# A change to a kernel

A Trainium2 kernel in Tile. Each change is traced through the code before it is run; then its result is given, and at the end why.

## The reference

~~~python
import jax, jax.numpy as jnp
from jax import lax
import numpy as np
D_MODEL = 2048
BATCH = 1
SEQ = 512
DEPTH = 1
CHUNK = 64
N_META = 16
HEAD_DIM = 128
D_ATTN = D_MODEL // 2
ATTN_HEADS = D_ATTN // HEAD_DIM
POOL_WINDOWS = (2, 4, 8, 16)
N_POOL_GROUPS = len(POOL_WINDOWS)
D_POOL = D_MODEL // 2
POOL_GROUP_DIM = D_POOL // N_POOL_GROUPS
D_FF = 11 * D_MODEL // 4
CONV_WIDTH = 3
Q_BLOCK = 128
EPS = 1e-6
SPLIT_SIZES = (D_ATTN, D_ATTN, D_ATTN, ATTN_HEADS, D_POOL, D_MODEL, D_MODEL)
SPLIT_IDX = tuple(int(i) for i in np.cumsum(SPLIT_SIZES)[:-1])
D_IN = sum(SPLIT_SIZES)
F_OFF = 3 * D_ATTN
kernel_name = 'hybrid_fox_pool_convffn'
def rmsnorm(x, g):
    xf = x.astype(jnp.float32)
    y = xf * lax.rsqrt(jnp.mean(xf * xf, axis=-1, keepdims=True) + EPS)
    return (y * g.astype(jnp.float32)).astype(x.dtype)
def forgetting_attention(q, k, v, logf):
    B, L, H, Dh = q.shape
    n_blocks = -(-L // Q_BLOCK)
    Lp = n_blocks * Q_BLOCK
    pad = ((0, 0), (0, Lp - L), (0, 0), (0, 0))
    q = jnp.pad(q, pad)
    k = jnp.pad(k, pad)
    v = jnp.pad(v, pad)
    logf = jnp.pad(logf, ((0, 0), (0, Lp - L), (0, 0)))
    c = jnp.cumsum(logf, axis=1)
    c = jnp.transpose(c, (0, 2, 1))
    scale = HEAD_DIM ** -0.5
    pos = jnp.arange(Lp)
    outs = []
    for i in range(n_blocks):
        q0, q1 = i * Q_BLOCK, (i + 1) * Q_BLOCK
        qb = q[:, q0:q1]
        kb = k[:, :q1]
        vb = v[:, :q1]
        s = jnp.einsum('bqhd,bkhd->bhqk', qb, kb).astype(jnp.float32) * scale
        bias = c[:, :, q0:q1, None] - c[:, :, None, :q1]
        mask = pos[q0:q1, None] >= pos[None, :q1]
        s = jnp.where(mask[None, None], s + bias, -jnp.inf)
        p = jax.nn.softmax(s, axis=-1).astype(vb.dtype)
        outs.append(jnp.einsum('bhqk,bkhd->bqhd', p, vb))
    o = jnp.concatenate(outs, axis=1)[:, :L]
    return o.reshape(B, L, H * Dh)
def multiscale_pool(u, pool_w, pool_scale):
    B, L, _ = u.shape
    uf = u.astype(jnp.float32).reshape(B, L, N_POOL_GROUPS, POOL_GROUP_DIM)
    csum = jnp.cumsum(uf, axis=1)
    pos = jnp.arange(L)
    outs = []
    for g, w in enumerate(POOL_WINDOWS):
        cg = csum[:, :, g]
        prev = jnp.pad(cg[:, :L - w], ((0, 0), (w, 0), (0, 0)))
        cnt = jnp.minimum(pos + 1, w).astype(jnp.float32)[None, :, None]
        outs.append((cg - prev) / cnt - uf[:, :, g])
    d = jnp.stack(outs, axis=2).astype(u.dtype)
    y = jnp.einsum('blgc,gcd->blgd', d, pool_w).reshape(B, L, D_POOL)
    return y * pool_scale
def mixer_block(h, w_in, b_in, w_attn_o, pool_w, pool_scale, w_pool_o, w_out):
    B, L, _ = h.shape
    z = h @ w_in + b_in
    q, k, v, f_logit, u, g_attn, g_pool = jnp.split(z, SPLIT_IDX, axis=-1)
    q = q.reshape(B, L, ATTN_HEADS, HEAD_DIM)
    k = k.reshape(B, L, ATTN_HEADS, HEAD_DIM)
    v = v.reshape(B, L, ATTN_HEADS, HEAD_DIM)
    logf = jax.nn.log_sigmoid(f_logit.astype(jnp.float32))
    attn = forgetting_attention(q, k, v, logf)
    pool = multiscale_pool(u, pool_w, pool_scale)
    m = jax.nn.sigmoid(g_attn) * (attn @ w_attn_o) + jax.nn.sigmoid(g_pool) * (pool @ w_pool_o)
    return m @ w_out
def causal_dwconv(a, conv_w, conv_b):
    L = a.shape[1]
    ap = jnp.pad(a, ((0, 0), (CONV_WIDTH - 1, 0), (0, 0)))
    out = conv_b
    for j in range(CONV_WIDTH):
        out = out + ap[:, j:j + L] * conv_w[j]
    return out
def conv_ffn(h, w_up, conv_w, conv_b, w_down):
    a = causal_dwconv(h @ w_up, conv_w, conv_b)
    gate, val = jnp.split(a, 2, axis=-1)
    return (jax.nn.gelu(gate, approximate=True) * val) @ w_down
def setup_inputs(seed: int = 0) -> dict:
    key = jax.random.key(seed)
    ks = jax.random.split(key, 18)
    f32 = jnp.float32
    nrm = lambda k, shape, s: jax.random.normal(k, shape, f32) * s
    gain = lambda k, n: jnp.ones((DEPTH, n), f32) + nrm(k, (DEPTH, n), 0.02)
    b_in = nrm(ks[4], (DEPTH, D_IN), 0.02)
    f_bias = jax.random.uniform(ks[5], (DEPTH, ATTN_HEADS), f32, 1.0, 5.0)
    b_in = b_in.at[:, F_OFF:F_OFF + ATTN_HEADS].add(f_bias)
    return {
        'x': nrm(ks[0], (BATCH, SEQ, D_MODEL), 1.0),
        'meta_tokens': nrm(ks[1], (N_META, D_MODEL), 1.0),
        'mix_pre_g': gain(ks[2], D_MODEL),
        'w_in': nrm(ks[3], (DEPTH, D_MODEL, D_IN), D_MODEL ** -0.5),
        'b_in': b_in,
        'w_attn_o': nrm(ks[6], (DEPTH, D_ATTN, D_MODEL), D_ATTN ** -0.5),
        'pool_w': nrm(ks[7], (DEPTH, N_POOL_GROUPS, POOL_GROUP_DIM, POOL_GROUP_DIM), POOL_GROUP_DIM ** -0.5),
        'pool_scale': jnp.ones((DEPTH, D_POOL), f32) + nrm(ks[8], (DEPTH, D_POOL), 0.1),
        'w_pool_o': nrm(ks[9], (DEPTH, D_POOL, D_MODEL), D_POOL ** -0.5),
        'w_out': nrm(ks[10], (DEPTH, D_MODEL, D_MODEL), D_MODEL ** -0.5),
        'mix_post_g': gain(ks[11], D_MODEL),
        'ffn_pre_g': gain(ks[12], D_MODEL),
        'w_ffn_up': nrm(ks[13], (DEPTH, D_MODEL, 2 * D_FF), D_MODEL ** -0.5),
        'ffn_conv_w': nrm(ks[14], (DEPTH, CONV_WIDTH, 2 * D_FF), CONV_WIDTH ** -0.5),
        'ffn_conv_b': nrm(ks[15], (DEPTH, 2 * D_FF), 0.02),
        'w_ffn_down': nrm(ks[16], (DEPTH, D_FF, D_MODEL), D_FF ** -0.5),
        'ffn_post_g': gain(ks[17], D_MODEL),
    }
def reference(x, meta_tokens, mix_pre_g, w_in, b_in, w_attn_o, pool_w, pool_scale, w_pool_o,
              w_out, mix_post_g, ffn_pre_g, w_ffn_up, ffn_conv_w, ffn_conv_b, w_ffn_down,
              ffn_post_g):
    B = x.shape[0]
    meta = jnp.broadcast_to(meta_tokens.astype(x.dtype)[None], (B, N_META, D_MODEL))
    r = jnp.concatenate([meta, x], axis=1)
    for l in range(DEPTH):
        h = rmsnorm(r, mix_pre_g[l])
        mix = mixer_block(h, w_in[l], b_in[l], w_attn_o[l], pool_w[l], pool_scale[l],
                          w_pool_o[l], w_out[l])
        r = r + rmsnorm(mix, mix_post_g[l])
        h = rmsnorm(r, ffn_pre_g[l])
        ff = conv_ffn(h, w_ffn_up[l], ffn_conv_w[l], ffn_conv_b[l], w_ffn_down[l])
        r = r + rmsnorm(ff, ffn_post_g[l])
    return r[:, N_META:]
_drawn_inputs = setup_inputs
def setup_inputs(seed=0):
    import zlib
    import numpy as np
    out = dict(_drawn_inputs(seed))
    spreads = {}
    factors = {'mix_pre_g': 2.981,
     'mix_post_g': 3.519,
     'ffn_pre_g': 3.493,
     'ffn_conv_b': 3.475,
     'ffn_post_g': 4.884}
    for name, (base, spread) in spreads.items():
        noise = np.random.default_rng([zlib.crc32(name.encode()), seed]).standard_normal(out[name].shape)
        drawn = base * np.exp(spread * noise) if base else spread * noise
        out[name] = __import__('jax').numpy.asarray(drawn.astype(out[name].dtype))
    for name, factor in factors.items():
        out[name] = (out[name] * factor).astype(out[name].dtype)
    return out
~~~

## The kernel

This version passes the check below. Parts that the changes do not touch are left out, as marked.

~~~python
from contextlib import ExitStack
import concourse.bass as bass
import concourse.tile as tile
from concourse import mybir
from concourse._compat import with_exitstack
F32 = mybir.dt.float32
F32R = mybir.dt.float32r
AF = mybir.ActivationFunctionType
OP = mybir.AluOpType
AX = mybir.AxisListType
PSUM = bass.MemoryType.PSUM
DRAM = bass.MemoryType.DRAM
RAW, HI, LO = 5, 4, 4
P = 128
D = 2048
KT = D // P
META = 16
SEQ = 512
L = META + SEQ
T0 = META - 2
NT = L - T0
NA = 258
NB = 256
HB = T0 + NA
H = 8
DFF = 5632
FT = DFF // P
GRP = 4
NG = FT // GRP
EPS = 1e-6
# ... lines 31 to 33 left out
C_G = [64, 80, 96, 112]
C_W = 128
C_B = C_W + 3 * 88
C_PS = C_B + 88
C_BF = C_PS + 8
C_N = C_BF + 1
def f32(ap):
    return ap.bitcast(F32)
@with_exitstack
def block(ctx, tc, xT, win, wf, wao, wpw, wpo, wout, wup, wdn, consts, out):
    nc = tc.nc
    ctx.enter_context(tc.manual_schedule())
    act, dve, pool, pe = nc.scalar, nc.vector, nc.gpsimd, nc.tensor
    cp = ctx.enter_context(tc.tile_pool(name="const", bufs=1))
    fp = ctx.enter_context(tc.tile_pool(name="act", bufs=70))
    wp = ctx.enter_context(tc.tile_pool(name="wts", bufs=2))
    sp = ctx.enter_context(tc.tile_pool(name="small", bufs=4))
    pp = ctx.enter_context(tc.tile_pool(name="psum", bufs=2, space=PSUM))
    dp = ctx.enter_context(tc.tile_pool(name="dram", bufs=1, space=DRAM))
    def F(name, dt=F32, n=L):
        return fp.tile([P, n], dt, name=name, tag="F")
    def mm_ps(name):
        return pp.tile([P, 1024], F32, name=name, tag="mm", bufs=3)
# ... lines 57 to 63 stand in the diff
    for h in range(H):
        order += [("in", h), ("in", 8 + h), ("in", 16 + h)]
    LAG = 4
    for i in range(16 + LAG):
        if i < 16:
            order.append(("in", 32 + i))
        if i >= LAG and (i - LAG) % 2 == 0:
            order.append(("ao", (i - LAG) // 2))
    order += [("in", 24 + j) for j in range(8)]
    LAG2 = 2
    for i in range(16 + LAG2):
        if i < 16:
            order.append(("in", 48 + i))
        if i == 0:
            order.append(("pw",))
        if i >= LAG2 and (i - LAG2) % 2 == 0:
            order.append(("po", (i - LAG2) // 2))
    order += [("out", i) for i in range(16)] * 2
    ups = lambda g: [("up", s * FT + g * GRP + f) for f in range(GRP) for s in (0, 1)]
# ... lines 83 to 91 left out
    raws, ready = [], []
    at = {"load": 0, "conv": 0, "use": 0}
    NL = 2 * len(order)
    def load_next():
        n = at["load"]
        if n < NL:
            key = order[n // 2]
            raw = wp.tile([P, 1024], F32, name="wraw", tag="wraw", bufs=RAW)
            c = 1024 * (n % 2)
            nc.sync.dma_start(raw, srcs[key[0]](*key[1:])[:, c:c + 1024])
            raws.append(raw)
            at["load"] += 1
    def convert_next(copy=act.copy):
        n = at["conv"]
        if n < NL - 8:
            if n == at["load"]:
                load_next()
            raw = raws[n]
            raws[n] = None
            hi = wp.tile([P, 1024], F32R, name="whi", tag="whi", bufs=HI)
            lo = wp.tile([P, 1024], F32R, name="wlo", tag="wlo", bufs=LO)
            copy(hi, raw)
# ... lines 114 to 137 stand in the diff
            split(raw, hi, lo)
            last_w.append((hi, lo))
            at["quarter"] += 1
            while at["load"] < min(NL, q // 2 + 1 + RAW):
                load_next()
        return last_w[i]
    last_w = []
    class Side:
        def __init__(self):
            self.gens, self.wait = [], 0.0
        def add(self, gen):
            self.gens.append(gen)
        def tick(self, us):
            if self.gens:
                self.wait -= us
            while self.gens and self.wait <= 0:
                try:
                    self.wait += next(self.gens[0])
                except StopIteration:
                    self.gens.pop(0)
        def finish(self):
            while self.gens:
                self.wait = 0.0
                self.tick(0.0)
    side = Side()
    def split(src, hi, lo):
        act.copy(hi, src)
        dve.tensor_tensor(lo, src, f32(hi), op=OP.subtract)
    def mm3(parts, nk, w, x):
        us = sum(3 * (xs.stop - xs.start) / 2330.0 for _, xs in parts)
        for k in range(nk):
            wh, wl = w(k)
            xh, xl = x(k)
            for j, (a, b) in enumerate(((wh, xh), (wh, xl), (wl, xh))):
                for po, xs in parts:
                    pe.matmul(po, a, b[:, xs], start=k == 0 and j == 0, stop=k == nk - 1 and j == 2)
            side.tick(us)
    ones = cp.tile([P, P], F32, name="ones")
# ... lines 176 to 239 stand in the diff
        yield 2.0
        act.activation(fa, fa, AF.Exp, scale=-1.0)
        dve.tensor_scalar(fb, fa, 1.0, None, op0=OP.add)
        act.activation(fc, fb, AF.Ln)
        yield 2.0
        dve.tensor_scalar(fb, fb, -1.0, None, op0=OP.add)
        dve.tensor_tensor(fa, fa, fb, op=OP.subtract)
        dve.tensor_tensor(fc, fc, fa, op=OP.add)
        dve.scalar_tensor_tensor(fx, fx, 0.0, fc, op0=OP.min, op1=OP.subtract)
        yield 2.0
        cur, nxt = fx, fa
        sh = 1
        while sh < L:
            dve.tensor_copy(nxt[:, :sh], cur[:, :sh])
# ... lines 254 to 264 stand in the diff
        dve.tensor_copy(ccol, pc[:, :32].rearrange("p (i h) -> p i h", h=H))
# ... lines 266 to 273 stand in the diff
        mm3([(ps[:, po], xs) for po, xs in parts], KT, w, lambda k: (xh[k], xl[k]))
        return ps[:, 248:776] if full else ps[:, 254:768]
    vmeta = cp.tile([P, H, META], F32, name="vmeta")
    ah, al = [None] * H, [None] * H
# ... lines 278 to 285 stand in the diff
            t = F("t_" + nm)
            dve.tensor_tensor(t[:, cols], ps, rstd[:, cols], op=OP.mult)
            if nm == "v":
                act.activation(t, t, AF.Identity, bias=b)
                r["v"] = t
                dve.tensor_copy(vmeta[:, h, :], t[:, :META])
            else:
                hi, lo = F(nm + "h", F32R), F(nm + "l", F32R)
                act.activation(hi[:, cols], t[:, cols], AF.Identity, bias=b)
                dve.scalar_tensor_tensor(lo[:, cols], t[:, cols], b, f32(hi[:, cols]), op0=OP.add, op1=OP.subtract)
# ... lines 296 to 307 stand in the diff
        return r
    def crow_load(h):
        crow = F("crow")
        nc.gpsimd.dma_start(crow, c_dram[h:h + 1, :].to_broadcast([P, L]))
        return crow
    def normalise(s, st, nk):
# ... lines 314 to 319 stand in the diff
        vT = r["v"]
        vh, vl = F("vh", F32R, SEQ), F("vl", F32R, SEQ)
        vmh = sp.tile([META, P], F32R, name="vmh", bufs=2)
        vml = sp.tile([META, P], F32R, name="vml", bufs=2)
        pv = s_ps("pv")
        for j in range(4):
            pe.transpose(pv[:, P * j:P * (j + 1)], vT[:, META + P * j:META + P * (j + 1)], ident)
        split(pv, vh, vl)
# ... lines 328 to 345 stand in the diff
                parts = [(ps[:, :max(nk, 256)], slice(0, max(nk, 256)))]
                pss = ps[:, :nk]
            else:
                ps = mm_ps("ps3")
                parts = [(ps[:, po], xs) for po, xs in FULL]
                pss = ps[:, 248:776]
            for j, (a, b) in enumerate(((qh, kh), (qh, kl), (ql, kh))):
                for po, xs in parts:
                    pe.matmul(po, a[:, q0:nk], b[:, xs], start=j == 0, stop=j == 2)
            s = F("s")
            dve.scalar_tensor_tensor(s[:, :nk], pss, SCALE, dd[:, :nk], op0=OP.mult, op1=OP.add)
            st = sp.tile([P, 4], F32, name="st", bufs=6)
            dve.reduce_max(st[:, 0:1], s[:, :nk], axis=AX.X)
# ... lines 359 to 387 stand in the diff
            c = slice(P * j, P * (j + 1))
            steps.append((vh[:, c], vl[:, c], pth[j], ptl[j], min(P * j, 256)))
        for n, (a, b, c, d, q0) in enumerate(steps):
            for j, (u, w) in enumerate(((a, c), (a, d), (b, c))):
                pe.matmul(pa[:, q0:], u, w[:, q0:], start=n == 0 and j == 0, stop=n == 4 and j == 2)
        ah[h], al[h] = F("ah", F32R), F("al", F32R)
        split(pa, ah[h][:, META:], al[h][:, META:])
        yield 0
    def meta_queries():
        d2 = cp.tile([2, H, META], F32, name="d2")
        dve.tensor_tensor(d2, ccol2.unsqueeze(2).to_broadcast([2, H, META]), cmeta, op=OP.subtract)
        dve.scalar_tensor_tensor(s2, s2, SCALE, d2, op0=OP.mult, op1=OP.add)
        pool.affine_select(s2, s2, [[0, H], [-1, META]], OP.is_ge, NEG, base=T0, channel_multiplier=1)
        m2 = cp.tile([2, H], F32, name="m2")
        z2 = cp.tile([2, H], F32, name="z2")
        dve.reduce_max(m2, s2, axis=AX.X)
        dve.tensor_tensor(s2, s2, m2.unsqueeze(2).to_broadcast([2, H, META]), op=OP.subtract)
        act.activation(s2, s2, AF.Exp)
        dve.reduce_sum(z2, s2, axis=AX.X)
        dve.reciprocal(z2, z2)
        dve.tensor_tensor(s2, s2, z2.unsqueeze(2).to_broadcast([2, H, META]), op=OP.mult)
        mask = cp.tile([P, H, 2], F32, name="mask")
        m1 = cp.tile([P, H, 2], F32, name="m1")
# ... lines 411 to 417 stand in the diff
        dve.tensor_tensor(bd, pt[:, :2].unsqueeze(1).to_broadcast([P, H, 2]), mask, op=OP.mult)
        vm = cp.tile([P, P], F32, name="vm")
# ... lines 420 to 426 stand in the diff
            split(pa[:, 2 * h:2 * h + 2], ah[h][:, T0:META], al[h][:, T0:META])
        yield 0
    def last_attention(h, r):
        yield from attention(h, r)
        yield from meta_queries()
    side.add(norm_x())
    for h in range(H):
        r = qkv(h)
        side.add(attention(h, r) if h < H - 1 else last_attention(h, r))
    def gate(name, m):
        return gate_act(proj(name, weights("in", m), False), m)
    def gate_act(ps, m):
        t = F("gt")
        dve.tensor_tensor(t[:, T0:], ps, rstd[:, T0:], op=OP.mult)
        act.activation(t[:, T0:], t[:, T0:], AF.Sigmoid, bias=col(C_BIN + m))
        return t
    def half_proj(name, w, i, xs_h, xs_l):
        ps = mm_ps(name)
        mm3([(ps[:, po], xs) for po, xs in TAIL], 8, lambda k: w(8 * (i % 2) + k), lambda k: (xs_h[k], xs_l[k]))
        return ps[:, 254:768]
    mp, sig = [], {}
# ... lines 448 to 462 left out
    def pool_out(g, w):
        for a in range(2):
            ps = mm_ps("py")
# ... lines 466 to 468 left out
            hi, lo = F("yh", F32R), F("yl", F32R)
# ... lines 470 to 473 left out
    for j in range(8):
        ps = proj("pu", weights("in", 24 + j), True)
        u, d = F("u"), F("d")
        win_ = 2 << (j // 2)
        dve.tensor_tensor(u, ps, rstd, op=OP.mult)
        act.activation(u, u, AF.Identity, bias=col(C_BIN + 24 + j))
        a, sh, v = u, 1, 0
        while sh < win_:
# ... lines 482 to 488 left out
            a, sh = b, sh * 2
        dve.scalar_tensor_tensor(d[:, T0:], a[:, T0:], 1.0 / win_, u[:, T0:], op0=OP.mult, op1=OP.subtract)
        if win_ == 16:
            dve.scalar_tensor_tensor(d[:, T0:T0 + 1], a[:, T0:T0 + 1], 1.0 / (T0 + 1), u[:, T0:T0 + 1],
                                     op0=OP.mult, op1=OP.subtract)
        dh[j], dl[j] = F("dh", F32R), F("dl", F32R)
        split(d[:, T0:], dh[j][:, T0:], dl[j][:, T0:])
    for i in range(16 + LAG2):
        if i < 16:
            ps = proj("pgp", weights("in", 48 + i), False)
            if i == 0:
                w = weights("pw")
                for g in range(4):
                    pool_out(g, w)
            sig[i] = gate_act(ps, 48 + i)
        if i >= LAG2:
            j = i - LAG2
            if j % 2 == 0:
                w = weights("po", j // 2)
            ps = half_proj("ppo", w, j, yh, yl)
            t = sig.pop(j)
            dve.tensor_tensor(t[:, T0:], t[:, T0:], ps, op=OP.mult)
            dve.tensor_tensor(mp[j][:, T0:], mp[j][:, T0:], t[:, T0:], op=OP.add)
    del xh, xl
# ... lines 513 to 522 stand in the diff
    def mixer_out(e):
        o, n, c = HALF[e]
        mix = []
        acc = F("acc2")
        for i in range(KT):
            w = weights("out", i)
            ps = s_ps("pw")
            mm3([(ps[:, :n], slice(c, c + n))], KT, w, lambda k: (mh[k], ml[k]))
            t = F("mix", n=NA)
            act.copy(t[:, :n], ps[:, :n])
            mix.append(t)
            if i == 0:
                act.activation(acc[:, :n], ps[:, :n], AF.Square)
            else:
                sq = F("sq2", n=NA)
                act.activation(sq[:, :n], ps[:, :n], AF.Square)
                dve.tensor_tensor(acc[:, :n], acc[:, :n], sq[:, :n], op=OP.add)
# ... lines 540 to 546 stand in the diff
            if i < KT:
                xs[i] = F("x2", n=NA)
# ... lines 549 to 599 stand in the diff
        ps = s_ps("pu0")
        mm3([(ps[:, :n], slice(0, n))], KT, w,
            lambda k: (hb[e][k][:, :n], hb[e][k][:, NA:NA + n]))
        dve.tensor_tensor(z[:, o:o + n], ps[:, :n], rs2[:, o:o + n], op=OP.mult)
    def up_full(m):
        w = weights("up", m)
        ps = mm_ps("pup")
        for k in range(KT):
            wh, wl = w(k)
            for j in range(3):
                a = (wh, wh, wl)[j]
                b = (0, NA, 0)[j]
                for e, (o, n, c) in enumerate(HALF):
                    pe.matmul(ps[:, 254 + o:254 + o + n], a, hb[e][k][:, b:b + n],
                              start=k == 0 and j == 0, stop=k == KT - 1 and j == 2)
            side.tick(3 * NT / 2330.0)
        z = F("z")
# ... lines 617 to 624 stand in the diff
        for f in range(GRP):
            for m in (f, FT + f):
                if e == 0:
# ... lines 628 to 635 stand in the diff
            ps = s_ps("pd") if a % 2 else mm_ps("pdm")
            mm3([(ps[:, :n], slice(c0, c0 + n))], GRP, lambda k: w(4 * a + k), lambda k: acts[k])
            sink(4 * m4 + a, ps[:, :n])
    def accumulate(i, ps):
        if yacc[i] is None:
            yacc[i] = F("yacc", n=SEQ)
            act.copy(yacc[i], ps)
        else:
# ... lines 644 to 673 stand in the diff
            wh, wl = wl_[i]
            ps = s_ps("pd") if i % 2 else mm_ps("pdm")
            mm3([(ps[:, :256], slice(c0, c0 + 256))], GRP,
# ... lines 677 to 691 stand in the diff
    import numpy as np
    a = {k: np.asarray(v) for k, v in inputs.items()}
    r = np.concatenate([a["meta_tokens"], a["x"][0]], axis=0)
    w_in, b_in = a["w_in"][0], a["b_in"][0]
    cols = np.r_[0:3072, 3080:8200]
    def stationary(w):
        k, m = w.shape
        return w.reshape(k // P, P, m // P, P).transpose(2, 1, 0, 3)
    def pairs(w):
        s = stationary(w)
        return s.reshape(s.shape[0] // 2, 2, P, s.shape[2], P).transpose(0, 2, 1, 3, 4)
    def vec(v):
        return v.reshape(-1, P).T
    wd = a["w_ffn_down"][0].reshape(NG, GRP, P, 4, 4, P).transpose(0, 3, 2, 4, 1, 5)
    bf = np.zeros((P, 1), b_in.dtype)
    bf[:H, 0] = b_in[3072:3080]
    consts = np.concatenate(
        [vec(b_in[cols])] + [vec(a[n]) for n in ("mix_pre_g", "mix_post_g", "ffn_pre_g", "ffn_post_g")]
        + [vec(a["ffn_conv_w"][0][j]) for j in range(3)] + [vec(a["ffn_conv_b"][0]), vec(a["pool_scale"][0]), bf],
        axis=1)
    pw = np.stack([stationary(a["pool_w"][0][g]).transpose(1, 0, 2, 3) for g in range(4)])
# ... lines 713 to 719 stand in the diff
        "wout": stationary(a["w_out"][0]).reshape(KT, P, 2048),
        "wup": stationary(a["w_ffn_up"][0]).reshape(2 * FT, P, 2048),
        "wdn": wd.reshape(NG, 4, P, 2048),
        "consts": consts,
    }
    return {k: np.ascontiguousarray(v) for k, v in res.items()}
def kernel(**inputs):
    import numpy as np
    import concourse.bacc as bacc
    from concourse.bass_utils import run_bass_kernel_spmd
# ... lines 730 to 732 left out
    out = nc.dram_tensor("out", (KT, P, SEQ), F32, kind="ExternalOutput").ap()
# ... lines 734 to 737 left out
    return np.ascontiguousarray(got.transpose(2, 0, 1).reshape(1, SEQ, D))
~~~

## The check

Each version is built for the chip and then run in the instruction-level simulator with its race detector on. The run must end, and the outputs must be finite and agree with the reference within bounds. A version can fail by a data race, a semaphore race, a deadlock, NaN or inf, wrong values, a read of memory that it has not written, or a refusal by the build. The simulator fills memory that was never written with NaN and refuses most reads of bytes that still belong to an earlier tile. Tile gives a tile its slot at its first write; tiles of one tag take their slots in the order in which the code first writes them, while other ready work may be reordered; a deadlock over slots is found when the kernel is built.

## Change 1, to the kernel above

~~~diff
--- before.py
+++ after.py
@@ -57,7 +57,6 @@
     def s_ps(name):
         return pp.tile([P, 512], F32, name=name, tag="s", bufs=2)
     cs = cp.tile([P, C_N], F32, name="cs")
-    nc.gpsimd.dma_start(cs, consts)
     def col(i, n=1):
         return cs[:, i:i + n]
     order = []
@@ -114,24 +113,25 @@
             dve.tensor_tensor(lo, raw, f32(hi), op=OP.subtract)
             ready.append((hi, lo))
             at["conv"] += 1
-    def weights(*key):
+    def weights(*key, ahead=1):
         n = at["use"]
         assert order[n] == key, (order[n], key)
         at["use"] += 1
-        while at["conv"] < min(NL - 8, 2 * n + 4):
+        while at["conv"] < min(NL - 8, 2 * n + 2 + (2 if ahead else -1)):
             convert_next()
-        while at["load"] < min(NL, 2 * n + 4 + RAW):
+        while at["load"] < min(NL, 2 * n + 2 + 2 * ahead + RAW):
             load_next()
-        halves = ready[2 * n:2 * n + 2]
-        ready[2 * n:2 * n + 2] = [None, None]
         def w(t):
+            if t >= 8 and ahead:
+                while at["conv"] < min(NL - 8, 2 * n + 5):
+                    convert_next()
             c = P * (t % 8)
-            hi, lo = halves[t // 8]
+            hi, lo = ready[2 * n + t // 8]
             return hi[:, c:c + P], lo[:, c:c + P]
         return w
     def last_weights(i):
         at["quarter"] = at.get("quarter", 2 * NL - 2 * 4 * 2)
-        while at["quarter"] < min(2 * NL, 2 * NL - 16 + i + 4):
+        while at["quarter"] < min(2 * NL, 2 * NL - 16 + i + 5):
             q = at["quarter"]
             raw = raws[q // 2][:, 512 * (q % 2):512 * (q % 2 + 1)]
             hi, lo = F("dh", F32R, 512), F("dl", F32R, 512)
@@ -176,64 +176,100 @@
     pool.memset(ones, 1.0)
     ident = cp.tile([P, P], F32, name="ident")
     pool.affine_select(ident, ones, [[1, P]], OP.is_equal, 0.0, base=0, channel_multiplier=-1)
-    def rstd_from(acc, dst, pieces):
-        for c in pieces:
-            n = c.stop - c.start
-            ps = s_ps("ps_rs")
-            pe.matmul(ps[:, :n], ones, acc[:, c], start=True, stop=True)
-            a, s, r = F("rs_a", n=n), F("rs_s", n=n), dst[:, c]
-            dve.tensor_scalar(a, ps[:, :n], 1.0 / D, EPS, op0=OP.mult, op1=OP.add)
-            act.activation(s, a, AF.Sqrt)
-            dve.reciprocal(r, s)
-            dve.tensor_tensor(s, a, r, op=OP.mult)
-            dve.scalar_tensor_tensor(s, s, -0.5, r, op0=OP.mult, op1=OP.mult)
-            dve.scalar_tensor_tensor(r, s, 1.5, r, op0=OP.add, op1=OP.mult)
+    def rstd_from(accs, dst, n, ps=None):
+        if ps is None:
+            ps, c0 = s_ps("ps_rs"), 0
+            parts = [(slice(0, n), slice(0, n))]
+        else:
+            c0, parts = 248, FULL
+        for po, c in parts:
+            for j, t in enumerate(accs):
+                pe.matmul(ps[:, po], ones, t[:, c], start=j == 0, stop=j == len(accs) - 1)
+        a, s = F("rs_a", n=n), F("rs_s", n=n)
+        dve.tensor_scalar(a, ps[:, c0:c0 + n], 1.0 / D, EPS, op0=OP.mult, op1=OP.add)
+        act.activation(s, a, AF.Sqrt)
+        dve.reciprocal(dst, s)
+        dve.tensor_tensor(s, a, dst, op=OP.mult)
+        dve.scalar_tensor_tensor(s, s, -0.5, dst, op0=OP.mult, op1=OP.mult)
+        dve.scalar_tensor_tensor(dst, s, 1.5, dst, op0=OP.add, op1=OP.mult)
     FULL = [(slice(248, 512), slice(0, 264)), (slice(512, 776), slice(264, 528))]
     TAIL = [(slice(254, 512), slice(T0, HB)), (slice(512, 768), slice(HB, L))]
-    wfr = cp.tile([P, KT * H], F32, name="wfr")
+    wfr = cp.tile([P, KT * H + KT], F32, name="wfr")
+    xr = [F("xr") for _ in range(KT)]
     nc.sync.dma_start(wfr, wf)
-    xr = [F("xr") for _ in range(KT)]
     for k in range(KT):
         nc.sync.dma_start(xr[k], xT[k])
-        if k in (5, 11, 15):
+        if k in (1, 7, 13, 15):
             load_next()
+        if k == 2:
+            nc.sync.dma_start(cs, consts)
+    warm = sp.tile([P, 1], F32, name="warm", bufs=1)
+    dve.memset(warm, 0.0)
+    act.activation(warm, warm, AF.Identity)
     wf_s2 = [wp.tile([P, 8, P], F32R, name="wf_s", tag="wlo", bufs=LO) for _ in range(2)]
-    wfr3 = wfr.rearrange("p (k m) -> p k m", m=H)
-    for t, wf_s in enumerate(wf_s2):
+    wfr3 = wfr[:, :KT * H].rearrange("p (k m) -> p k m", m=H)
+    dve.memset(f32(wf_s2[0]), 0.0)
+    pool.memset(f32(wf_s2[1]), 0.0)
+    def split_f(t):
         src = wfr3[:, 8 * t:8 * t + 8]
-        dve.memset(f32(wf_s), 0.0)
-        act.copy(wf_s[:, :, 0:H], src)
-        dve.tensor_tensor(wf_s[:, :, 32:32 + H], src, f32(wf_s[:, :, 0:H]), op=OP.subtract)
+        act.copy(wf_s2[t][:, :, 0:H], src)
+        dve.tensor_tensor(wf_s2[t][:, :, 32:32 + H], src, f32(wf_s2[t][:, :, 0:H]), op=OP.subtract)
     xh = [F("xh", F32R) for _ in range(KT)]
     xl = [F("xl", F32R) for _ in range(KT)]
+    xacc = [F("acc"), F("acc")]
+    sq = {}
+    def square_sum(k):
+        if k >= 2:
+            (pool if k % 2 else dve).tensor_tensor(xacc[k % 2], xacc[k % 2], sq.pop(k), op=OP.add)
+    pf, pq = [s_ps("pf"), s_ps("pf")], mm_ps("pq")
+    w_f = lambda k: wf_s2[k // 8][:, k % 8]
+    w_q = None
     for k in range(KT):
-        g = col(C_G[0] + k)
+        g = wfr[:, KT * H + k:KT * H + k + 1]
+        if k == 0:
+            split_f(0)
         act.activation(xh[k], xr[k], AF.Identity, scale=g)
         dve.scalar_tensor_tensor(xl[k], xr[k], g, f32(xh[k]), op0=OP.mult, op1=OP.subtract)
-    convert_next(pool.tensor_copy)
-    convert_next(pool.tensor_copy)
-    pf = mm_ps("pf")
-    for k in range(KT):
+        if k == 1:
+            w_q = weights("in", 0, ahead=0)
+            split_f(1)
+        if k < 2:
+            act.activation(xacc[k], xr[k], AF.Square)
+        else:
+            sq[k] = F("sq")
+            if k % 2:
+                pool.tensor_tensor(sq[k], xr[k], xr[k], op=OP.mult)
+            else:
+                act.activation(sq[k], xr[k], AF.Square)
+        if k >= 3:
+            square_sum(k - 3)
         for j, b in enumerate((xh, xl)):
-            for po, xs in FULL:
-                pe.matmul(pf[:, po], wf_s2[k // 8][:, k % 8], b[k][:, xs], start=k == 0 and j == 0, stop=k == KT - 1 and j == 1)
+            for po, xs in zip(pf, (slice(0, 264), slice(264, L))):
+                pe.matmul(po[:, :264], w_f(k), b[k][:, xs], start=k == 0 and j == 0, stop=k == KT - 1 and j == 1)
+        for kk in ((), (0, 1))[k == 1] if k < 2 else (k,):
+            for j, (a, b) in enumerate(((0, xh), (0, xl), (1, xh))):
+                for po, xs in TAIL:
+                    pe.matmul(pq[:, po], w_q(kk)[a], b[kk][:, xs], start=kk == 0 and j == 0,
+                              stop=kk == KT - 1 and j == 2)
+        if k == 7:
+            convert_next()
+    for k in range(KT - 3, KT):
+        square_sum(k)
+    pq = pq[:, 254:768]
     rstd = cp.tile([P, L], F32, name="rstd")
     c_dram = dp.tile([H, L], F32, name="c_dram")
     ccol = cp.tile([P, 4, H], F32, name="ccol")
     ccol2 = cp.tile([2, H], F32, name="ccol2")
     cmeta = cp.tile([2, H, META], F32, name="cmeta")
     def norm_x():
-        acc = F("acc")
-        act.activation(acc, xr[0], AF.Square)
-        for k in range(1, KT):
-            act.activation(xr[k], xr[k], AF.Square)
-            dve.tensor_tensor(acc, acc, xr[k], op=OP.add)
-        yield 15.0
-        rstd_from(acc, rstd, [slice(0, 264), slice(264, L)])
-    def forget(r):
+        yield 7.0
+        rstd_from(xacc, rstd, L, mm_ps("ps_rs"))
+    def forget():
         fx, fa, fb, fc = (F(n)[:H] for n in ("fx", "fa", "fb", "fc"))
-        act.copy(fa, pf[32:32 + H, 248:776])
-        dve.tensor_tensor(fx, fa, pf[:H, 248:776], op=OP.add)
+        for e in range(2):
+            c = slice(264 * e, 264 * e + 264)
+            act.copy(fa[:, c], pf[e][32:32 + H, :264])
+            dve.tensor_tensor(fx[:, c], fa[:, c], pf[e][:H, :264], op=OP.add)
         dve.tensor_tensor(fx, fx, rstd[:H], op=OP.mult)
         act.activation(fx, fx, AF.Identity, bias=cs[:H, C_BF:C_BF + 1])
         act.activation(fa, fx, AF.Abs)
@@ -254,11 +290,10 @@
             dve.tensor_tensor(nxt[:, sh:], cur[:, sh:], cur[:, :L - sh], op=OP.add)
             cur, nxt = nxt, (fb if nxt is fa else fa)
             sh *= 2
-            if sh in (8, 64):
-                yield 2.0
+            yield 2.0
         nc.gpsimd.dma_start(c_dram, cur)
         nc.gpsimd.dma_start(cmeta, c_dram[:, :META].unsqueeze(0).to_broadcast([2, H, META]))
-        yield 6.0
+        yield 12.0
         pc = s_ps("pc")
         for i in range(4):
             pe.transpose(pc[:, 8 * i:8 * i + 8], cur[:, META + P * i:META + P * (i + 1)], ident[:H, :H])
@@ -266,8 +301,6 @@
         pc2 = s_ps("pc2")
         pe.transpose(pc2[:2, :H], cur[:, T0:META], ident[:H, :H])
         dve.tensor_copy(ccol2, pc2[:2, :H])
-        r["crow"] = crow_load(0)
-        yield 3.0
     def proj(name, w, full):
         ps = mm_ps(name)
         parts = FULL if full else TAIL
@@ -278,8 +311,6 @@
     s2 = cp.tile([2, H, META], F32, name="s2")
     def qkv(h):
         r = {}
-        if h:
-            r["crow"] = crow_load(h)
         def evac(nm, base, full, ps):
             cols = slice(0, L) if full else slice(T0, L)
             b = col(C_BIN + base + h)
@@ -296,12 +327,13 @@
                 r[nm] = (hi, lo)
         todo = []
         for nm, base, full in (("q", 0, False), ("k", 8, True), ("v", 16, True)):
+            if h == 0 and nm == "q":
+                todo.append((nm, base, full, pq))
+                continue
             todo.append((nm, base, full, proj("p" + nm, weights("in", base + h), full)))
-            if h == 0 and nm == "q":
-                continue
             if h == 0 and nm == "k":
                 side.finish()
-                side.add(forget(r))
+                side.add(forget())
             for e in todo:
                 evac(*e)
             todo = []
@@ -314,6 +346,7 @@
         dve.reciprocal(st[:, 3:4], st[:, 2:3])
         dve.tensor_scalar(s[:, :nk], s[:, :nk], st[:, 3:4], None, op0=OP.mult)
     def attention(h, r):
+        crow = crow_load(h)
         yield 3.0
         qh, ql = r["q"]
         kh, kl = r["k"]
@@ -328,18 +361,18 @@
         pvm = s_ps("pvm")
         pe.transpose(pvm[:META, :P], vT[:, :META], ident)
         split(pvm[:META, :P], vmh, vml)
-        yield 1.5
+        yield 2.0
         p2 = s_ps("p2")
         for j, (a, b) in enumerate(((qh, kh), (qh, kl), (ql, kh))):
             pe.matmul(p2[:, :256], a[:, T0:T0 + P], b[:, :256], start=j == 0, stop=j == 2)
         dve.tensor_copy(s2[:, h, :], p2[:2, :META])
-        yield 1.2
+        yield 1.5
         probs = [None] * 4
         for i in (3, 2, 1, 0):
             q0 = META + P * i
             nk = q0 + P
             dd = F("dd")
-            act.activation(dd[:, :nk], r["crow"][:, :nk], AF.Identity, scale=-1.0, bias=ccol[:, i, h:h + 1])
+            act.activation(dd[:, :nk], crow[:, :nk], AF.Identity, scale=-1.0, bias=ccol[:, i, h:h + 1])
             pool.affine_select(dd[:, q0:nk], dd[:, q0:nk], [[-1, P]], OP.is_ge, NEG, base=0, channel_multiplier=1)
             if i < 3:
                 ps = s_ps("ps")
@@ -359,29 +392,29 @@
             dve.tensor_scalar(st[:, 1:2], st[:, 0:1], -1.0, None, op0=OP.mult)
             act.activation(s[:, :nk], s[:, :nk], AF.Exp, bias=st[:, 1:2], accum_out=st[:, 2:3])
             probs[i] = (s, st, nk)
-            yield 2.2
+            yield 2.6
             if i < 3:
                 normalise(*probs[i + 1])
         normalise(*probs[0])
-        yield 1.5
+        yield 2.5
         pth, ptl = [None] * 4, [None] * 4
         for j in (3, 2, 1, 0):
-            pt = s_ps("pt")
+            pt = (s_ps if j % 2 else mm_ps)("pt")
             for i in range(j, 4):
                 pe.transpose(pt[:, P * i:P * (i + 1)], probs[i][0][:, META + P * j:META + P * (j + 1)], ident)
             hi, lo = F("pth", F32R, SEQ), F("ptl", F32R, SEQ)
             if j == 3:
                 pool.memset(f32(hi[:, 256:384]), 0.0)
                 pool.memset(f32(lo[:, 256:384]), 0.0)
-            split(pt[:, P * j:], hi[:, P * j:], lo[:, P * j:])
+            split(pt[:, P * j:512], hi[:, P * j:], lo[:, P * j:])
             pth[j], ptl[j] = hi, lo
-            yield 1.2
+            yield 1.4
         pm = s_ps("pm")
         for i in range(4):
             pe.transpose(pm[:META, P * i:P * (i + 1)], probs[i][0][:, :META], ident)
         mh, ml = F("pth", F32R, SEQ), F("ptl", F32R, SEQ)
         split(pm[:META], mh[:META], ml[:META])
-        yield 2.8
+        yield 3.0
         pa = s_ps("pa")
         steps = [(vmh, vml, mh[:META], ml[:META], 0)]
         for j in range(4):
@@ -411,7 +444,7 @@
         on = ones[:, :16].rearrange("p (h q) -> p h q", q=2)
         pool.affine_select(m1, on, [[-META, H], [0, 2]], OP.is_ge, 0.0, base=0, channel_multiplier=1)
         pool.affine_select(mask, m1, [[META, H], [0, 2]], OP.is_ge, 0.0, base=META - 1, channel_multiplier=-1)
-        yield 2
+        yield 4.0
         pt = s_ps("pt2")
         pe.transpose(pt[:, :2], s2.rearrange("q h k -> q (h k)"), ident[:2, :2])
         bd = cp.tile([P, H, 2], F32, name="bd")
@@ -420,7 +453,7 @@
         pvm = s_ps("pvm2")
         pe.transpose(pvm[:, :P], vmeta.rearrange("p h k -> p (h k)"), ident)
         dve.tensor_copy(vm, pvm[:, :P])
-        yield 2
+        yield 4.0
         pa = s_ps("pa2")
         pe.matmul(pa[:, :16], vm, bd.rearrange("p h q -> p (h q)"), start=True, stop=True)
         for h in range(H):
@@ -513,10 +546,16 @@
     HALF = [(0, NA, T0), (NA, NB, HB)]
     mh = [F("mh", F32R) for _ in range(KT)]
     ml = [F("ml", F32R) for _ in range(KT)]
-    for o, n, c in HALF:
+    def split_m(e, ks):
+        o, n, c = HALF[e]
+        for k in ks:
+            split(mp[k][:, c:c + n], mh[k][:, c:c + n], ml[k][:, c:c + n])
+    def split_m_later():
         for k in range(KT):
-            split(mp[k][:, c:c + n], mh[k][:, c:c + n], ml[k][:, c:c + n])
-    del mp
+            yield 1.0
+            split_m(1, [k])
+    split_m(0, range(KT))
+    side.add(split_m_later())
     r_dram = dp.tile([KT, P, SEQ], F32, name="r_dram")
     hb = [[], []]
     rs2 = rstd[:, T0:]
@@ -540,7 +579,7 @@
         return mix, acc
     def mixer_norm(e, mix, acc, pace):
         o, n, c = HALF[e]
-        yield 2.0
+        yield 4.0
         rs1, acc2 = F("rs1", n=NA), F("acc3", n=NA)
         xs = [None] * (KT + 3)
         def x_load(i):
@@ -549,51 +588,58 @@
                 nc.sync.dma_start(xs[i][:, :n], xT[i][:, c:c + n])
         for i in range(3):
             x_load(i)
-        rstd_from(acc, rs1, [slice(0, n)])
-        for i in range(KT + 1):
+        rstd_from([acc], rs1[:, :n], n)
+        rows = []
+        for i in range(KT + 2):
             yield pace
             if i < KT:
                 t = mix[i]
                 dve.scalar_tensor_tensor(t[:, :n], t[:, :n], col(C_G[1] + i), rs1[:, :n], op0=OP.mult, op1=OP.mult)
-            if i:
-                lo_part()
-                if i > 1:
+            if i >= 2:
+                p, hl, g, sq = rows[i - 2]
+                dve.scalar_tensor_tensor(hl[:, NA:NA + n], p[:, :n], g, f32(hl[:, :n]), op0=OP.mult, op1=OP.subtract)
+                if i > 2:
                     pool.tensor_tensor(acc2[:, :n], acc2[:, :n], sq[:, :n], op=OP.add)
+                rows[i - 2] = None
             if i < KT:
-                dve.tensor_tensor(t[:, :n], t[:, :n], xs[i][:, :n], op=OP.add)
+                pool.tensor_tensor(t[:, :n], t[:, :n], xs[i][:, :n], op=OP.add)
                 xs[i] = None
                 x_load(i + 3)
-                hl = F("h2", F32R, 516)
-                g = col(C_G[2] + i)
-                act.activation(hl[:, :n], t[:, :n], AF.Identity, scale=g)
-                sq = F("sq3", n=NA) if i else acc2
-                act.activation(sq[:, :n], t[:, :n], AF.Square)
-                hb[e].append(hl)
+                rows.append((t, F("h2", F32R, 516), col(C_G[2] + i), F("sq3", n=NA) if i else acc2))
                 s = max(c, META)
                 nc.sync.dma_start(r_dram[i][:, s - META:c + n - META], t[:, s - c:n])
-                def lo_part(t=t, hl=hl, g=g):
-                    dve.scalar_tensor_tensor(hl[:, NA:NA + n], t[:, :n], g, f32(hl[:, :n]),
-                                             op0=OP.mult, op1=OP.subtract)
+            if 1 <= i <= KT:
+                p, hl, g, sq = rows[i - 1]
+                act.activation(hl[:, :n], p[:, :n], AF.Identity, scale=g)
+                act.activation(sq[:, :n], p[:, :n], AF.Square)
+                hb[e].append(hl)
         yield 3.0
-        rstd_from(acc2, rs2[:, o:o + n], [slice(0, n)])
-    side.add(mixer_norm(0, *mixer_out(0), 4.3))
+        rstd_from([acc2], rs2[:, o:o + n], n)
+    st = mixer_out(0)
+    side.finish()
+    side.add(mixer_norm(0, *st, 4.3))
     st = mixer_out(1)
     side.finish()
-    side.add(mixer_norm(1, *st, 1.9))
+    side.add(mixer_norm(1, *st, 1.75))
     yacc = [None] * KT
-    def up_conv(z, m):
-        a = F("cv", n=SEQ)
-        act.activation(a, z[:, 2:NT], AF.Identity, scale=col(C_W + 2 * 88 + m), bias=col(C_B + m))
-        dve.scalar_tensor_tensor(a, z[:, 1:NT - 1], col(C_W + 88 + m), a, op0=OP.mult, op1=OP.add)
-        dve.scalar_tensor_tensor(a, z[:, 0:SEQ], col(C_W + m), a, op0=OP.mult, op1=OP.add)
-        return a
-    def combine(zg, zv, f):
-        g, v = up_conv(zg, f), up_conv(zv, FT + f)
+    def combine(zg, zv, f, acts):
+        v, g = F("cv", n=SEQ), F("cv", n=SEQ)
+        ms = ((zg, g, f), (zv, v, FT + f))
+        for z, a, m in ms:
+            act.activation(a, z[:, 2:NT], AF.Identity, scale=col(C_W + 2 * 88 + m), bias=col(C_B + m))
+        yield 1.5
+        for z, a, m in ms:
+            dve.scalar_tensor_tensor(a, z[:, 1:NT - 1], col(C_W + 88 + m), a, op0=OP.mult, op1=OP.add)
+        for z, a, m in ms:
+            dve.scalar_tensor_tensor(a, z[:, 0:SEQ], col(C_W + m), a, op0=OP.mult, op1=OP.add)
         act.activation(g, g, AF.Gelu_apprx_tanh)
+        yield 2.0
         dve.tensor_tensor(g, g, v, op=OP.mult)
+        yield 0.7
         hi, lo = F("fh", F32R, SEQ), F("fl", F32R, SEQ)
         split(g, hi, lo)
-        return hi, lo
+        acts.append((hi, lo))
+        yield 0.1
     def up_half(e, m, z):
         o, n, c = HALF[e]
         w = weights("up", m)
@@ -617,8 +663,13 @@
         dve.tensor_tensor(z[:, :NT], ps[:, 254:768], rs2, op=OP.mult)
         return z
     def up_group(g):
-        return [combine(up_full(g * GRP + f), up_full(FT + g * GRP + f), g * GRP + f) for f in range(GRP)]
+        acts = []
+        for f in range(g * GRP, (g + 1) * GRP):
+            zg, zv = up_full(f), up_full(FT + f)
+            side.add(combine(zg, zv, f, acts))
+        return acts
     zs = {}
+    cur = []
     for e in range(2):
         if e == 1:
             side.finish()
@@ -628,8 +679,7 @@
                     zs[m] = F("z")
                 up_half(e, m, zs[m])
             if e == 1:
-                zs["act", f] = combine(zs.pop(f), zs.pop(FT + f), f)
-    cur = [zs["act", f] for f in range(GRP)]
+                side.add(combine(zs.pop(f), zs.pop(FT + f), f, cur))
     def down(g, m4, acts, c0, n, sink):
         w = weights("dn", g, m4)
         for a in range(4):
@@ -644,30 +694,45 @@
             dve.tensor_tensor(yacc[i], yacc[i], ps, op=OP.add)
     for g in range(NG - 1):
         nxt = up_group(g + 1)
+        assert len(cur) == GRP
         for m4 in range(4):
             down(g, m4, cur, 0, SEQ, accumulate)
         cur = nxt
-    rr = []
-    def load_rr():
-        for i in range(KT):
-            r = F("rr", n=SEQ)
-            nc.sync.dma_start(r, r_dram[i])
-            rr.append(r)
-            yield 1.0
-    def final(c0, acc):
-        yield 1.0
+    side.finish()
+    def final(c0, accs, rr):
+        yield 4.0
         rs3 = F("rs3", n=256)
-        rstd_from(acc, rs3, [slice(0, 256)])
-        for i in range(KT):
-            y = yacc[i][:, c0:c0 + 256]
-            dve.scalar_tensor_tensor(y, y, col(C_G[3] + i), rs3, op0=OP.mult, op1=OP.mult)
-            (dve if i % 3 == 2 else pool).tensor_tensor(y, y, rr[i][:, c0:c0 + 256], op=OP.add)
-            nc.sync.dma_start(out[i][:, c0:c0 + 256], y)
-            yield 0.9
+        rstd_from(accs, rs3, 256)
+        ys = [yacc[i][:, c0:c0 + 256] for i in range(KT)]
+        def scale(eng, i):
+            if c0:
+                eng.tensor_tensor(ys[i], ys[i], rs3, op=OP.mult)
+            else:
+                dve.scalar_tensor_tensor(ys[i], ys[i], col(C_G[3] + i), rs3, op0=OP.mult, op1=OP.mult)
+        def add_out(eng, i):
+            eng.tensor_tensor(ys[i], ys[i], rr[i // 2][:, 256 * (i % 2):256 * (i % 2) + 256], op=OP.add)
+            nc.sync.dma_start(out[i][:, c0:c0 + 256], ys[i])
+        for i in range(0, KT - 1, 3):
+            for f in (scale, add_out):
+                for j, eng in enumerate((dve, dve, pool)):
+                    f(eng, i + j)
+            yield 2.2
+        for f in (scale, add_out):
+            f(dve, KT - 1)
     wl_ = [None] * KT
     for e in range(2):
         c0 = 256 * e
         acc = F("acc4", n=256)
+        accs, todo = [acc], []
+        def square(i, y):
+            sq = F("sq4", n=256) if i else acc
+            act.activation(sq, y, AF.Square)
+            if e:
+                act.activation(y, y, AF.Identity, scale=col(C_G[3] + i))
+            if i >= KT - 3:
+                accs.append(sq)
+            elif i:
+                (dve if i % 2 else pool).tensor_tensor(acc, acc, sq, op=OP.add)
         for i in range(KT):
             if e == 0:
                 wl_[i] = last_weights(i)
@@ -677,15 +742,17 @@
                 lambda k: (wh[:, P * k:P * (k + 1)], wl[:, P * k:P * (k + 1)]), lambda k: cur[k])
             y = yacc[i][:, c0:c0 + 256]
             dve.tensor_tensor(y, y, ps[:, :256], op=OP.add)
-            if i == 0:
-                act.activation(acc, y, AF.Square)
-            else:
-                sq = F("sq4", n=256)
-                act.activation(sq, y, AF.Square)
-                (dve if i == KT - 1 else pool).tensor_tensor(acc, acc, sq, op=OP.add)
-        if e == 0:
-            side.add(load_rr())
-        side.add(final(c0, acc))
+            todo.append((i, y))
+            if i >= 2:
+                square(*todo.pop(0))
+        for t in todo:
+            square(*t)
+        rr = []
+        for i in range(0, KT, 2):
+            rr.append(F("rr", n=SEQ))
+            nc.sync.dma_start(rr[-1].rearrange("p (a n) -> p a n", a=2),
+                              r_dram[i:i + 2, :, c0:c0 + 256].rearrange("a p n -> p a n"))
+        side.add(final(c0, accs, rr))
     side.finish()
 _ORDER = ["xT", "win", "wf", "wao", "wpw", "wpo", "wout", "wup", "wdn", "consts"]
 def _arrange(inputs):
@@ -713,7 +780,8 @@
     res = {
         "xT": r.T.reshape(KT, P, L),
         "win": stationary(w_in[:, cols]).reshape(64, P, 2048),
-        "wf": w_in[:, 3072:3080].reshape(KT, P, H).transpose(1, 0, 2).reshape(P, KT * H),
+        "wf": np.concatenate([w_in[:, 3072:3080].reshape(KT, P, H).transpose(1, 0, 2).reshape(P, KT * H),
+                              vec(a["mix_pre_g"][0])], axis=1),
         "wao": pairs(a["w_attn_o"][0]).reshape(8, P, 2048),
         "wpw": pw.transpose(1, 0, 2, 3, 4).reshape(P, 2048),
         "wpo": pairs(a["w_pool_o"][0]).reshape(8, P, 2048),
~~~

### Trace

1. Hunks in order.
- `cs` load moves from the GpSimd queue to `nc.sync` at `k == 2`.
- `weights`: new `ahead`; `w(t)` converts lazily (tags `whi`, `wlo`, `wraw`).
- `last_weights`: lookahead `+ 5`.
- `rstd_from` takes a list of accumulators and an optional `mm` tile.
- Prologue: `wfr` widens to 144 columns; `warm`; `wf_s2` memsets; `xacc`, `sq`; `pf` becomes two `s` tiles; `pq` an `mm` tile.
- `norm_x`, `forget`: new `pf` reads, new yields; `crow_load` moves into `attention`.
- `qkv`: head 0 q comes from `pq`.
- `attention`, `meta_queries`: yields; `pt` alternates `s` and `mm`.
- `split_m` second half becomes a side generator.
- `mixer_norm` re-pipelined through `rows`.
- `combine` becomes a generator; assert on `cur`.
- `final`, `square`, `rr` reworked.
- Host: `wf` gains the gain columns.

2. Weight slots in the prologue, 4 each for `whi` and `wlo`. `wf_s2` takes `wlo` slots 1 and 2 at the memsets. At k=1, `weights("in", 0, ahead=0)` converts while conv < 0+2-1 = 1, so half 0 takes the third. After k=7, `convert_next()` gives half 1 the fourth, and `w_q(8)` reads `ready[1]`, which exists. Loads: 4 in the x loop, then up to 0+2+0+5 = 7. Loads 5 and 6 wait for `wraw` 0 and 1, which the conversions on ACT and DVE release; behind them on the sync queue there is only later weight traffic until `mixer_norm`. `weights("in", 8)` (n=1) converts up to 6: in `wlo`, halves 2 to 5 take the slots of `wf_s2`, whose last reader is the k=15 `pf` matmul, and of halves 0 and 1, read by `pq` matmuls written earlier.

3. Does the lazy conversion close a cycle? For key n, at t=8 conv goes to 2n+5, so half 2n+4 is converted. Live halves are 2n..2n+3, and half 2n+4 needs the slot of 2n. In `mm3`, `up_full` and the first of a `half_proj` pair, half 2n is read only for t<8, and those matmuls precede `w(8)` in code. `half_proj` uses `8 * (i % 2) + k` and `down` uses `4 * a + k`, both rising in t. `pool_out`'s use of `w` is in left-out lines. At n+1 entry, half 2n+5 needs 2n+1, already consumed, except that of an `ao` or `po` key whose second `half_proj` is written after the next gate's `weights`. The call `w(t)` reads `ready[2 * n + t // 8]` with its own captured n, so the index stays right.

4. `cs` first read. Prologue gains now come from `wfr[:, 128 + k]`, filled by the host with `vec(mix_pre_g)`, shape [128,16]. The first `cs` read is in `evac` or `forget`, after `nc.sync.dma_start(cs, consts)` in code.

5. PSUM slots, `s` 2 and `mm` 3. `pf` holds both `s` slots until `forget` reads them. `norm_x` uses `mm_ps("ps_rs")`, not `s`. During the k projection, `pq`, `pk` and `ps_rs` fill the 3 `mm` slots. Ticks are 3·528/2330 = 0.68; the first tick runs to `yield 7.0`, and `rstd_from` is traced about 11 trips later. `pv` waits for `ps_rs` or `pq`, both evacuated by code written before it. `forget`'s first segment runs on the first tick of the v projection and reads `pf`; `pc` comes later and finds a released slot.

6. Accumulation flags. `pf[0]`, `pf[1]` are separate banks. `pq` parts are columns 254:512 and 512:768, two banks, with `start` only at kk=0, j=0. The tuple gives () at k=0, (0,1) at k=1, then (k,). `rstd_from` with `FULL` writes 248:512 and 512:776, each group complete over both `xacc`, and reads 248:776. Each bank has one open group.

7. Sum of squares. `xacc[0]`, `xacc[1]` are written at k=0,1. `square_sum(k-3)` for k=3..15 covers 0..12, skipping 0 and 1; the tail covers 13..15. So 2..15 are each added once by parity. GpSimd operands are SBUF tiles. `xr` is no longer squared in place. Tag F count at k=0: 16 `xr` plus growing `xh`, `xl`, at most 48 + 2 + about 4 `sq`, under 70.

8. Who writes `c_dram` before `crow_load(0)`? `Side` runs only `gens[0]`; `forget` was added before `attention(0)`, so `nc.gpsimd.dma_start(c_dram, cur)` is traced first, as are `ccol` and `ccol2`. In `forget`, `act.copy(fa[:, c], ...)` and the add cover columns 0:264 and 264:528, the whole of L.

9. `pt` from `mm_ps` for j=2,0: transposes land in columns P·i < 512, and `split(pt[:, P * j:512], hi[:, P * j:], ...)` matches 512 − 128j columns. It is allocated mid-projection with one or two other `mm` tiles whose evacuation is already traced, and it is released by its own split. The same pattern exists for `ps3`, and here the split follows at once in the same segment.

10. `split_m_later` writes columns 272:528 of `mh`, `ml` while `mixer_out(0)` reads 14:272. `side.finish()` after `mixer_out(0)` traces all of them before `mixer_out(1)` reads. `mp` tiles live longer: 16 `mp` + 32 + `acc`, with splits at one per 1.0 against 16·0.33 = 5.3 per `mix` tile, so `mp` drains in about 3 tiles. Peak near 55.

11. `mixer_norm`. Trip i appends row i; `1 <= i <= KT` writes `hl` high and `sq` for row i−1; trip i≥2 writes the low part of row i−2. Row 0 squares into `acc2` at i=1; adds start at i=3 with row 1 and end at i=17 with row 15. `hb[e]` gets 16 entries in order. `up_half(1, ...)` follows `side.finish()`; e=0 norm is finished before `mixer_norm(1)`.

12. The assert. A `combine` waits 1.5+2.0+0.7+0.1 = 4.3. One `up_full` ticks 16·0.66 = 10.6. At g=0 the last group-0 combine completes during the first `up_full`. For later g, the last combine of `nxt` completes in the four `down` calls (0.66 per trip, 64 trips). `acts.append` precedes the last yield, order follows f. After the loop `side.finish()` is only a guard: the last `cur` is already filled. Arguments: `zg` is f, `zv` is FT+f, matching the weight order. `v` is declared first but `g` written first; slots go by first write.

13. `last_weights` at `+ 5`: i=0 converts 5 quarters, capped at 2·NL; the `append` and load lines behave as before, and F gains 2 tiles early. Peak F at the end: 16 `yacc`, 8 `cur`, 32 quarters, 8 `rr` = 64, plus `acc`, 3 kept `sq`, = 68, plus `rs3`, `rs_a` = 70. `rs_s` then needs a slot: the kept `sq` and `acc` are released by the `ones` matmuls before `rs_a` is written, so slots free. Meanwhile e=1 `acc` appears at i=2 and `sq4` from i=3; `final(0)` runs after 4.0 of ticks at 0.33, within 12 trips, that is in i=2. At that point 68, with `acc` following when i=2 squares row 0 (69), and quarters 0 and 1 (4 tiles) have had their last read at e=1. Room remains.

14. Final values. e=0: `scale` multiplies by gain and `rs3`. e=1: `square` squares first, then scales `y` by the gain on ACT, and `scale` multiplies only by `rs3`. Rows 13..15 go into `accs`, 1..12 into `acc`. `range(0, 15, 3)` covers 0..14, then 15. `rr[i // 2]` holds rows i, i+1 at 256 columns each, partition dim leading on the SBUF side. `accs` and `rr` are passed per e.

15. Forecast. No step reached a fault. The riskiest new access is the F tag near 70 in the last phase, closed by the release of the weight quarters during e=1 and by `yield 4.0` delaying `rs3`; next is the lazy conversion, closed by rising t. The version is expected to pass.

Verdict before the run: it passes the check (chance of passing: 66 in 100).

### Result

The version passed the check.

## Why change 1 passed

A near version produced NaN or inf:

~~~text
NonfiniteError: c_dram_421 has 67584 nan elements, 100%
~~~

From that version to this one:

~~~diff
--- before.py
+++ after.py
@@ -265,5 +265,5 @@
         yield 7.0
         rstd_from(xacc, rstd, L, mm_ps("ps_rs"))
-    def forget(r):
+    def forget():
         fx, fa, fb, fc = (F(n)[:H] for n in ("fx", "fa", "fb", "fc"))
         for e in range(2):
@@ -302,6 +302,4 @@
         pe.transpose(pc2[:2, :H], cur[:, T0:META], ident[:H, :H])
         dve.tensor_copy(ccol2, pc2[:2, :H])
-        r["crow"] = crow_load(0)
-        yield 3.0
     def proj(name, w, full):
         ps = mm_ps(name)
@@ -314,6 +312,4 @@
     def qkv(h):
         r = {}
-        if h:
-            r["crow"] = crow_load(h)
         def evac(nm, base, full, ps):
             cols = slice(0, L) if full else slice(T0, L)
@@ -338,5 +334,5 @@
             if h == 0 and nm == "k":
                 side.finish()
-                side.add(forget(r))
+                side.add(forget())
             for e in todo:
                 evac(*e)
@@ -351,4 +347,5 @@
         dve.tensor_scalar(s[:, :nk], s[:, :nk], st[:, 3:4], None, op0=OP.mult)
     def attention(h, r):
+        crow = crow_load(h)
         yield 3.0
         qh, ql = r["q"]
@@ -376,5 +373,5 @@
             nk = q0 + P
             dd = F("dd")
-            act.activation(dd[:, :nk], r["crow"][:, :nk], AF.Identity, scale=-1.0, bias=ccol[:, i, h:h + 1])
+            act.activation(dd[:, :nk], crow[:, :nk], AF.Identity, scale=-1.0, bias=ccol[:, i, h:h + 1])
             pool.affine_select(dd[:, q0:nk], dd[:, q0:nk], [[-1, P]], OP.is_ge, NEG, base=0, channel_multiplier=1)
             if i < 3:
~~~

The easiest break was the read of `c_dram` by `crow_load`. This change slows `forget`: the scan now has `yield 2.0` on every trip, 10 trips for `sh` = 1 to 512. The yields ahead of `nc.gpsimd.dma_start(c_dram, cur)` add to 3·2.0 + 10·2.0 = 26.0. `forget` is added after the k projection, so only the v projection ticks it within `qkv(0)`: 16·0.68 = 10.9.

In the near version `if h: r["crow"] = crow_load(h)` stood at the top of `qkv`, so `qkv(1)` traced its load before the store. A read traced first gets no dependency on a later write, and the simulator fills unwritten memory with NaN. The message fits: `c_dram_421 has 67584 nan elements, 100%`, and 67584 = 128·528, the `to_broadcast([P, L])` view of one row. The message does not name the head, but the count leaves only h=1: the q and k projections of `qkv(1)` bring the ticks to 10.9 + 10.6 + 10.9 = 32.4, past 26.0, so the store is traced before `qkv(2)`.

The rule comes from the code: `Side.tick` advances only `self.gens[0]`. With `crow = crow_load(h)` inside `attention`, added after `forget`, every load follows the store.

The earlier passing kernel had the same line in `qkv`, protected by shorter pacing: 3·2.0 + 2·2.0 = 10.0 < 10.9. The run was in the simulator; the chip is not run.

The trace in hindsight. Step 8 decided it: `Side` runs only `gens[0]`, and `forget` precedes `attention`.

False steps:
- Step 7, "48 + 2 + about 4 `sq`": `sq[k]` is summed at trip k+3, and `xr` tiles free as they are consumed, so this was an upper bound, not a fault; its label "at k=0" is wrong, the peak is at later k.
- Step 2, "whose last reader is the k=15 `pf` matmul": this holds for `wf_s2[1]` only; `w_f` indexes `wf_s2[k // 8]`, so `wf_s2[0]` is last read at k=7.
- Step 9, "whose evacuation is already traced": the projection in progress holds one `mm` tile whose evacuation is traced later; `pt` takes one of the other two slots.

Step 3 rested on left-out lines for `pool_out`. Step 13's F counts were estimates. The pass settles the slot doubts of steps 2, 3, 5 and 13 for the build, and the assert of step 12.

To carry over. When yields in a side generator are lengthened, add them up to the line that stores a DRAM scratch tile and compare with the ticks before each load of it in the main code. A load traced before the store reads unwritten memory.
